# A change to a kernel

A Trainium2 kernel in raw Bass. Each change is traced through the code before it is run; then its result is given, and at the end why.

## The inputs

From the reference program:

~~~python
D_MODEL = 2048
BATCH = 1
SEQ = 256
DEPTH = 1
GRID_W = 64
D_ATTN = D_MODEL // 2
HEAD_DIM = 128
N_ATTN_HEADS = D_ATTN // HEAD_DIM
WIN_R = 8
WIN_C = 16
D_REC = D_MODEL - D_ATTN
REC_BLOCKS = 8
REC_BLOCK_W = D_REC // REC_BLOCKS
CONV_W = 4
C_RG = 8.0
D_IN_PROJ = 3 * D_ATTN + 2 * D_REC
D_FF = -(-8 * D_MODEL // (3 * 256)) * 256
D_PLE = 256
EPS = 1e-6
NEG_INF = -1e9
A_HEADS = D_MODEL // (2 * HEAD_DIM)
A_WIDTH = A_HEADS * HEAD_DIM
DILATED_PAIRS = ((128, 1), (512, 4), (2048, 16))
BLK = 128
ROPE_THETA = 500000.0
A_ROT_DIM = HEAD_DIM // 4
B_HEADS = D_MODEL // (2 * HEAD_DIM)
MLA_Q_RANK = D_MODEL // 4
MLA_KV_RANK = D_MODEL // 4
MLA_NOPE = 128
MLA_ROPE = 64
MLA_V = 128
B_WIDTH = B_HEADS * MLA_V
MIX_WIDTH = A_WIDTH + B_WIDTH
IN_SPLITS = [A_WIDTH, 2 * A_WIDTH, 3 * A_WIDTH, 3 * A_WIDTH + MLA_Q_RANK,
             3 * A_WIDTH + MLA_Q_RANK + MLA_KV_RANK]
IN_COLS = 3 * A_WIDTH + MLA_Q_RANK + MLA_KV_RANK + MLA_ROPE
PEER_HEADS = 8
PEER_N_KEYS = 128
def setup_inputs(seed=0):
    out = dict(first_inputs(seed))
    for name, value in second_inputs(seed + 1).items():
        if name != "x":
            out[name + "_2"] = value
    return out
def setup_inputs(seed=0):
    import zlib
    import numpy as np
    out = dict(_drawn_inputs(seed))
    spreads = {}
    factors = {'b_rg_a': 8.0, 'b_rg_i': 6.383, 'g_ple_pre': 3.607}
    for name, (base, spread) in spreads.items():
        noise = np.random.default_rng([zlib.crc32(name.encode()), seed]).standard_normal(out[name].shape)
        drawn = base * np.exp(spread * noise) if base else spread * noise
        out[name] = __import__('jax').numpy.asarray(drawn.astype(out[name].dtype))
    for name, factor in factors.items():
        out[name] = (out[name] * factor).astype(out[name].dtype)
    return out
~~~

## The kernel

This version passes the check below. Parts that the changes do not touch are left out, as marked.

~~~python
from contextlib import ExitStack, contextmanager
import numpy as np
import concourse.bass as bass
from concourse import mybir
ALU = mybir.AluOpType
ACT = mybir.ActivationFunctionType
AXX = mybir.AxisListType.X
F32 = mybir.dt.float32
F32R = mybir.dt.float32r
I32 = mybir.dt.int32
U32 = mybir.dt.uint32
P = 128
S = 256
T = S // P
D = 2048
# ... lines 16 to 24 left out
KF = FF // P
# ... lines 26 to 41 left out
BAND = 512
CH = 2048
SLOTS = 8
DOWN = KF
# ... lines 46 to 48 left out
ADA_EARLY = 1
ADA_DOWN = ADA_EARLY + KF // 4
ADA_FFN = ADA_DOWN + 7
# ... lines 52 to 61 left out
def down_ada_ends(g):
    return next(m for m in range(DOWN) if (g - ADA_DOWN + 1) * KD <= down_ada(m).stop)
# ... lines 64 to 91 left out
def build_program(nc, io):
    PLAN, N_CHUNKS = stream_plan()
    with ExitStack() as ctx:
# ... lines 95 to 101 left out
        def sem(name):
            if name not in sems:
                sems[name] = ctx.enter_context(nc.semaphore(name))
            return sems[name]
        ring = sb("ring", [P, SLOTS * CH])
        resid = sb("resid", [P, T, D])
        nat = sb("nat", [P, T, D])
# ... lines 109 to 122 left out
        st = sb("st", [P, 32])
        stats = sb("stats", [P, T, 4, 6])
        mv = sb("mv", [P, T, 2])
# ... lines 126 to 130 left out
        bank = [ctx.enter_context(nc.psum_tensor(f"bank{i}", [P, BAND], F32)) for i in range(8)]
# ... lines 132 to 239 left out
        ple_dram = nc.dram_tensor("ple_dram", [P, T * D], F32).ap()
        gelu_dram = nc.dram_tensor("gelu_dram", [P, NEB * S], F32).ap()
        mod_dram = nc.dram_tensor("mod_dram", [6, D], F32).ap()
# ... lines 243 to 245 left out
        for n in ("x_in", "cols_in", "consts_in", "bias_in", "rg_in", "bias_masked", "dve_step", "act_step",
                  "pool_step", "ones_set", "rms_in", "root_out", "hn_ready", "xr_padded",
                  "conv_done", "gates", "gates_taken", "gates_ready", "rec_b2", "rec_root",
                  "rec_scan", "rec_sum", "rec_sq", "row_in", "ssq_in", "resid_piece", "silu_done",
                  "ada_used", "ada_rounded", "ada_sum", "ada_rowsum", "mod_ready", "mod_b_in", "mod_out",
# ... lines 251 to 254 left out
                  "topk_exp_in", "topk_exp_out", "modc_ready", "softplus_in", "softplus_exp",
                  "hid_hi", "hid_ready", "chosen", "gate_summed", "dots_summed", "x_normed",
                  "pproj_in", "pproj_in2", "ple_copied", "ple_stored", "heads_summed", "rec_hi_out",
# ... lines 258 to 264 stand in the diff
        SPLIT_DOWN = SPLIT_GU + 2 * KF
        SPLIT_PG = SPLIT_DOWN + DOWN
        SPLIT_P2 = SPLIT_PG + 16
        SPLIT_PQ, SPLIT_EXP = SPLIT_P2 + P2_N, SPLIT_P2 + P2_N + 16
        assert SPLIT_EXP == N_CHUNKS and SPLIT_P2 == PLAN["lat"]["chunk"]
# ... lines 270 to 272 left out
        def wait_multiplied(eng, phase, j, it=0, per=0):
# ... lines 274 to 280 left out
        def ada_bank(g):
            return bank[0 if isinstance(g, int) and ADA_DOWN - 1 <= g < ADA_DOWN + 3 else 4]
        def wait_bank(pe, phase, o, it=0, per=0):
# ... lines 284 to 286 left out
        def loop(eng, n):
            return eng.Fori(0, n)
        class Steps:
# ... lines 290 to 301 left out
            def loop(self, n, per):
                with self.eng.Fori(0, n) as it:
                    start, self.off = self.n, it * per
                    yield it
                    assert self.n == start + per, (self.n - start, per)
                self.off = 0
                self.n = start + n * per
# ... lines 309 to 423 left out
        class PacedDVE:
# ... lines 425 to 468 left out
            def low(self, h):
# ... lines 470 to 479 left out
                v.scalar_tensor_tensor(out=self.lo[:, h, :], in0=bank[7][:, 0:S],
                                       scalar=self.gain_of(h), in1=self.hi[:, h, :].bitcast(F32), op0=ALU.mult,
                                       op1=ALU.subtract).then_inc(sem(f"{kind}_lo"), 1)
# ... lines 483 to 520 left out
        def mod_hi(a, steps, name, k, hi):
            ps = bank[4 + k % 4][:, 0:S]
            a.wait_ge(sem("x_turned"), TURN_AT[name] + k + 1)
            if k % 2:
                if k >= 2:
                    a.wait_ge(sem("x_lo_out"), TURN_AT[name] + k - 1)
# ... lines 527 to 531 left out
        def mod_lo(v, steps, name, k, hi, lo):
            v.wait_ge(sem("x_hi_out"), TURN_AT[name] + k + 1)
            if k % 2 == 0:
                if k >= 2:
                    v.wait_ge(sem("x_lo_out"), TURN_AT[name] + k - 1)
                steps.link(v.tensor_scalar(pT[:, 0, :], bank[4 + k % 4][:, 0:S], modc[:, 0, k:k + 1], modc[:, 1, k:k + 1],
                                           ALU.mult, ALU.add))
            v.tensor_tensor(lo[:, k, :], pT[:, k % 2, :], hi[:, k, :].bitcast(F32), ALU.subtract).then_inc(
                sem("x_lo_out"), 1)
        def split_turn_lo(v, name, n, hi, lo, scale):
            for k in range(n):
                v.wait_ge(sem("x_hi_out"), TURN_AT[name] + k + 1)
                v.scalar_tensor_tensor(out=lo[:, k, :], in0=bank[4 + k % 4][:, 0:S], scalar=scale(k),
                                       in1=hi[:, k, :].bitcast(F32), op0=ALU.mult, op1=ALU.subtract).then_inc(
                    sem("x_lo_out"), 1)
            v.wait_ge(sem("x_lo_out"), TURN_AT[name] + n)
        @block.sync
        def _(sp_):
# ... lines 550 to 590 left out
            def gateup_round(it, loads):
                for j in range(8):
                    if j < loads:
                        sp_.wait_ge(multiplied, SPLIT_GU + j + 1 + 8 * it)
# ... lines 595 to 632 left out
            sp_.dma_start(mod_rows_u[0:1, :], io["b_ada"][:, G2 * D:(G2 + 1) * D]).then_inc(sem("mod_u_in"), 16)
# ... lines 634 to 640 left out
            sp_.wait_ge(sem("mod_ready"), ADA_G)
# ... lines 642 to 645 left out
            for n in range(2 * T):
                ts, cs = slice(n // 2 * P, (n // 2 + 1) * P), slice(n % 2 * D // 2, (n % 2 + 1) * D // 2)
                sp_.wait_ge(sem("out_ready"), n + 1)
                sp_.dma_start(io["out"][0, ts, cs], resid[:, n // 2, cs]).then_inc(sem("out_done"), 16)
            sp_.wait_ge(sem("out_done"), 16 * 2 * T)
        @block.tensor
        def _(pe):
# ... lines 653 to 677 left out
            for k in range(KD):
                ks = slice(k * P, (k + 1) * P)
                pe.wait_ge(sem("x_lo_out"), TURN_AT["n1"] + k + 1)
# ... lines 681 to 744 left out
            def ada_sum(g, hi=ada_hi, lo=ada_lo):
                pe.wait_ge(sem("ada_sum"), g + 1)
                pe.matmul(ada_bank(g)[:, 0:ADA_W], ones_r, hi, start=True, stop=False)
                pe.matmul(ada_bank(g)[:, 0:ADA_W], ones_r, lo, start=False, stop=True).then_inc(sem("ada_rowsum"), 1)
# ... lines 749 to 758 left out
            for n in range(N_IN + 13, N_IN + 16):
                m = wout_chunk(n, (0,))
                if n % 2:
# ... lines 762 to 769 stand in the diff
            def gateup_round(it, first=False):
                for j in range(8):
                    if j == 1:
                        ada_sum(ADA_EARLY - 1 + it)
# ... lines 774 to 777 left out
                    pe.wait_ge(sem("hi_ready" if high_first else "lo_ready"), SPLIT_GU + j + 1 + 8 * it)
                    wait_bank(pe, "gateup", j, it, 8)
                    if high_first:
# ... lines 781 to 783 left out
                        wait_lo(pe, SPLIT_GU + j)
# ... lines 785 to 789 left out
                    for k in range(KD):
                        ks = slice(k * P, (k + 1) * P)
                        if first and j == 0:
                            pe.wait_ge(sem("x_lo_out"), TURN_AT["h3"] + k + 1)
# ... lines 794 to 801 left out
            pe.wait_ge(sem("mod_ready"), ADA_DOWN - 1)
            def down_chunk(m, halves=range(T), between=None):
                half, q, c = m // (2 * HID_Q), m // 2 % HID_Q, 2 * (m // (2 * HID_Q)) + m % 2
                high_first = m == DOWN - 1 and 0 in halves
                if 0 in halves:
                    pe.wait_ge(sem("hi_ready" if high_first else "lo_ready"), SPLIT_DOWN + m + 1)
                    pe.wait_ge(sem("hid_ready"), half * HID_Q + q + 1)
                    if q == 0 and half:
                        pe.wait_ge(sem("mod_ready"), ADA_DOWN + 3)
# ... lines 811 to 815 left out
                for k in range(4):
                    if k == 2 and between:
                        between()
                    ks = slice(k * BAND, (k + 1) * BAND)
                    for t in halves:
                        ts = slice(t * P, (t + 1) * P)
# ... lines 822 to 825 left out
            def down_sums(m):
                if m == 2:
                    pe.wait_ge(taken, out_no("down", 0))
                    ada_sum(ADA_DOWN - 1)
                for g in range(ADA_DOWN, ADA_FFN - 1):
                    if m == down_ada_ends(g):
                        if g >= ADA_DOWN + 3:
                            pe.wait_ge(taken, out_no("down", 4))
                        ada_sum(g)
            for m in range(DOWN - 3):
                down_chunk(m, between=lambda: down_sums(m)).then_inc(multiplied, 1)
            for m in range(DOWN - 3, DOWN):
                i = down_chunk(m, (0,))
                if m >= DOWN - 2:
                    i.then_inc(sem("down_half"), 1)
# ... lines 841 to 849 stand in the diff
                    m = pe.transpose(bank[4 + k % 4][:, t * P:(t + 1) * P], resid[:, t, k * P:(k + 1) * P], ident[:, :])
                m.then_inc(sem("x_turned"), 1)
            def n4_next(k):
                pe.wait_ge(sem("x_lo_out"), TURN_AT["n4"] + k + 1)
# ... lines 854 to 867 left out
                                    of_half(n4_lo, 4 * q), q == 0, q == 3, halves,
                                    each=(lambda k: n4_next(4 * q + k)) if c == 0 else None)
            for k in range(4):
# ... lines 871 to 876 stand in the diff
                    ada_sum(ADA_FFN)
# ... lines 878 to 886 stand in the diff
            def x2_next(k):
                pe.wait_ge(sem("x_lo_out"), TURN_AT["n5"] + k + 1)
                if k + 4 < KD:
                    x2_turn(k + 4)
            def x2_chunk(i, phase, j, each=None, between=None):
                c, q = j // 4, j % 4
                wait_lo(pe, SPLIT_P2 + i)
                if q == 0:
                    wait_bank(pe, phase, 2 * c + 1)
                moving_chunk(SPLIT_P2 + i, lambda t: out_bank(phase, 2 * c + t), of_half(x2_hi, 4 * q),
                             of_half(x2_lo, 4 * q), q == 0, q == 3, between=between, each=each).then_inc(multiplied, 1)
            def lat_turn(k):
                pe.wait_ge(sem("lat_ready"), 1 + k // KL)
                if k >= 4:
                    pe.wait_ge(sem("x_lo_out"), TURN_AT["n6"] + k - 3)
# ... lines 902 to 904 left out
            def head_turn(e):
                turned, tv, ta = turn_sems("tq")
                if e == 0:
                    pe.wait_ge(sem("x_lo_out"), TURN_AT["n6"] + 2 * KL)
# ... lines 909 to 948 left out
            def lat_tokens(i, o, k0, between=None, each=None):
                wait_lo(pe, SPLIT_P2 + i)
# ... lines 951 to 1016 left out
            def kr_turn():
                pe.wait_ge(sem("kr_summed"), 1)
                pe.wait_ge(sem("x_lo_out"), TURN_AT["n6"] + 2 * KL)
                for t in range(T):
                    m = pe.transpose(bank[4][:, t * 64:(t + 1) * 64], krT[:, t * P:(t + 1) * P], ident[0:64, 0:64])
                m.then_inc(sem("kr_turned"), 1)
# ... lines 1023 to 1030 left out
            pe.wait_ge(sem("x_lo_out"), TURN_AT["n6"] + 2 * KL)
# ... lines 1032 to 1042 left out
            def wo_a_chunk(j):
                c, q = j // 2, j % 2
                wait_lo(pe, SPLIT_P2 + OA_AT + j)
# ... lines 1046 to 1054 left out
            def wo_b_chunk(b, halves=range(T), between=None):
                c, q = OB_ORDER[b]
                if 0 in halves:
                    wait_lo(pe, SPLIT_P2 + OB_AT + b)
# ... lines 1059 to 1088 left out
            for it in range(2):
# ... lines 1090 to 1096 left out
                for j in range(8):
# ... lines 1098 to 1108 left out
                    for k in range(KD):
# ... lines 1110 to 1114 left out
                        if n == SPLIT_PQ:
                            pe.wait_ge(sem("x_lo_out"), TURN_AT["h2"] + k + 1)
# ... lines 1117 to 1150 left out
            pe.wait_ge(sem("mod_ready"), ADA_G)
            def values_of_block(j, it, start=False, stop=False):
# ... lines 1153 to 1155 left out
                for t in reversed(range(T)):
                    if start and t == 0:
                        pe.wait_ge(sem("gelu_done"), NEB)
                    for c in range(D // BAND):
                        ts = slice((j % 2) * S + t * P, (j % 2) * S + (t + 1) * P)
                        cs = slice(c * BAND, (c + 1) * BAND)
# ... lines 1162 to 1170 left out
            for t in range(T):
                for j in range(NEB - PARTS, NEB):
# ... lines 1173 to 1176 left out
                    for c in range(D // BAND):
                        ts = slice((j % 2) * S + t * P, (j % 2) * S + (t + 1) * P)
                        cs = slice(c * BAND, (c + 1) * BAND)
# ... lines 1180 to 1185 left out
        def _(a):
# ... lines 1187 to 1204 left out
            def upper_in(n):
                a.wait_ge(raw_loaded[n % RAW], 16 * (n // RAW + 1))
                if n >= PARTS:
                    a.wait_ge(multiplied, n - PARTS + 1)
                a.activation(ffn_hi[n % PARTS], ffn_raw[n % RAW], ACT.Copy).then_inc(sem("hi_ready"), 1)
            def ada_upper(g, acc=ada_acc, hi=ada_hi):
                a.wait_ge(sem("ada_used"), ADA_SLOTS + KD * g + KD)
                a.wait_ge(sem("ada_rowsum"), g + 1)
                a.activation(hi, acc, ACT.Copy).then_inc(sem("ada_rounded"), 1)
# ... lines 1214 to 1218 left out
            a.activation(resid[:, 1, :], nat[:, 1, :], ACT.Square, accum_out=st[:, 1:2]).then_inc(sem("x_normed"), 1)
# ... lines 1220 to 1332 left out
            for i in range(4, 13):
# ... lines 1334 to 1339 left out
                upper_in(N_IN + 3 + i)
                if i == 10:
                    ada_upper(0)
            def mixed_squares(n, t, c):
                a.wait_ge(sem("mixed_piece"), n + 1)
                a.activation(bank[5][:, :], mixed1[:, t, c * BAND:(c + 1) * BAND], ACT.Square,
                             accum_out=ssq[:, t, c:c + 1]).then_inc(sem("mixed_sq"), 1)
                a.wait_ge(sem("mixed_sq"), n + 1)
# ... lines 1348 to 1350 left out
            def resid_squares(n0, halves=range(T), junk=bank[6][:, :]):
                for t in halves:
                    for c in range(4):
                        a.wait_ge(sem("resid_piece"), n0 + t * 4 + c + 1)
                        if n0 + t + c:
                            a.wait_ge(sem("ssq_in"), n0 + t * 4 + c)
# ... lines 1357 to 1362 stand in the diff
                root(t, 2 + t, 1)
                resid_squares(0, (t,))
                root(t, 2 + t, 1)
# ... lines 1366 to 1373 stand in the diff
                wait_multiplied(a, "gateup", j - PARTS, it, 8)
                a.activation(ffn_hi[j % PARTS], ffn_raw[j % RAW], ACT.Copy).then_inc(sem("hi_ready"), 1)
            def gated(it, uppers):
                for j in range(4):
# ... lines 1378 to 1381 left out
                    for c in (2 * j, 2 * j + 1):
                        if c == 7:
                            ada_upper(ADA_EARLY + it)
# ... lines 1385 to 1399 left out
            with loop(a, KF // 4 - 1) as it:
# ... lines 1401 to 1408 left out
            for m in range(4, DOWN):
                if m % 2 == 0 and 2 <= m // 2 < 2 * HID_Q:
                    hidden_hi(m // 2)
# ... lines 1412 to 1418 stand in the diff
                a.wait_ge(raw_loaded[j % RAW], 16 * ((SPLIT_PG + j) // RAW + 1))
                wait_multiplied(a, "pgate", j - PARTS)
                a.activation(ffn_hi[j % PARTS], ffn_raw[j % RAW], ACT.Copy).then_inc(sem("hi_ready"), 1)
            def down_squares(t):
                for c in (2, 3):
                    if t == 0:
                        a.wait_ge(sem("down_half"), c - 1)
                    else:
                        wait_multiplied(a, "down", DOWN - 4 + c)
# ... lines 1428 to 1452 left out
                    n4_upper(4 * q + k)
            pgate_upper(4)
# ... lines 1455 to 1460 stand in the diff
                elif t == 0:
                    a.wait_ge(sem("pgate_half"), 1)
# ... lines 1463 to 1466 left out
            for j in range(4, 16):
# ... lines 1468 to 1474 left out
                if j == 13:
                    ada_upper(ADA_FFN)
            def n5_half(t, first, last):
                a.wait_ge(sem("root_taken"), 5 + t)
                a.activation(nat[:, t, first:last], resid[:, t, first:last], ACT.Identity, scale=st[:, 16 + t:17 + t],
                             bias=st[:, 26 + t:27 + t]).then_inc(sem("hn_ready"), 1)
# ... lines 1481 to 1483 left out
            upper_in(SPLIT_P2)
# ... lines 1485 to 1489 left out
            root(0, 2, 1)
            root(1, 3, 1)
# ... lines 1492 to 1505 stand in the diff
                    wait_multiplied(a, "lat", 4 * c + 3)
                    ps = out_bank("lat", 2 * c + t)
# ... lines 1508 to 1537 left out
            for i in range(4, P2_N - 3):
# ... lines 1539 to 1555 left out
                if i == 16:
                    a.wait_ge(sem("kr_turned"), 1)
                    a.activation(rot[:, :, 8 * 64:9 * 64], bank[4][:, 0:T * 64].rearrange("p (t c) -> p t c", t=T),
                                 ACT.Copy).then_inc(sem("kr_out"), 1)
# ... lines 1560 to 1598 left out
            a.activation(nat[:, 0, :], resid[:, 0, :], ACT.Square, bias=st[:, 29:30], accum_out=st[:, 31:32]).then_inc(
# ... lines 1600 to 1691 left out
        def _(v):
# ... lines 1693 to 1731 left out
            def lower_in(n, part=None):
                v.wait_ge(sem("hi_ready"), n + 1)
                cs = slice(0, CH) if part is None else slice(part * CH // 2, (part + 1) * CH // 2)
                i = v.tensor_tensor(raw_lo[n % RAW][:, cs], ffn_raw[n % RAW][:, cs], ffn_hi[n % PARTS][:, cs].bitcast(F32),
                                    ALU.subtract)
                if part == 0:
                    mark(i)
                else:
                    i.then_inc(sem("lo_ready"), 1)
# ... lines 1741 to 1743 left out
            for k in range(KD):
                v.wait_ge(sem("x_hi_out"), TURN_AT["n1"] + k + 1)
                v.scalar_tensor_tensor(out=x1_lo[:, k, :], in0=bank[4 + k % 4][:, 0:S], scalar=x_gain(k),
                                       in1=x1_hi[:, k, :].bitcast(F32), op0=ALU.mult, op1=ALU.subtract).then_inc(
                    sem("x_lo_out"), 1)
# ... lines 1749 to 1856 left out
            for b in range(RB):
# ... lines 1858 to 1860 left out
                v.scalar_tensor_tensor(out=rec1_lo[:, b, :], in0=recH[:, b * S:(b + 1) * S], scalar=gain("g_rec_out")(b),
                                       in1=rec1_hi[:, b, :].bitcast(F32), op0=ALU.mult, op1=ALU.subtract).then_inc(
# ... lines 1863 to 1868 left out
            def ada(k, g, ring_=ada_ring, acc=ada_acc):
                s = k % ADA_SLOTS
                v.wait_ge(ada_loaded[s // 2], 16 * (KD // ADA_SLOTS) * g + 16 * (k // ADA_SLOTS + 1))
                if k == 0:
                    if not isinstance(g, int) or g:
                        v.wait_ge(sem("ada_sum"), g)
# ... lines 1875 to 1880 left out
            def ada_end(g, acc=ada_acc, hi=ada_hi, lo=ada_lo):
                v.wait_ge(sem("ada_rounded"), g + 1)
                v.wait_ge(sem("ada_rowsum"), g + 1)
                v.tensor_tensor(lo, acc, hi.bitcast(F32), ALU.subtract).then_inc(sem("ada_sum"), 1)
            def ada_row(g):
                v.wait_ge(sem("ada_rowsum"), g + 2)
                v.wait_ge(sem("mod_b_in"), 16 * g + 16)
                v.tensor_tensor(mod_row[0:1, :], ada_bank(g)[0:1, 0:ADA_W], mod_row[0:1, :], ALU.add).then_inc(
                    sem("mod_ready"), 1)
# ... lines 1890 to 1892 left out
            def mixed_in(n, t, c):
                o = 8 + 2 * c + t
                if t == 0 and c >= 2:
                    v.wait_ge(sem("mixed_half"), c - 1)
                else:
                    wait_multiplied(v, "wout", 9 + 2 * c)
                v.wait_ge(taken, out_no("wout", 8) + n)
                cs = slice(c * BAND, (c + 1) * BAND)
                v.scalar_tensor_tensor(out=mixed1[:, t, cs], in0=wout_bank(o)[:, :], scalar=st[:, 22 + t:23 + t],
# ... lines 1902 to 1907 stand in the diff
                rms_n[0] += 1
                v.tensor_scalar(st[:, t:t + 1], st[:, t:t + 1], 1.0 / D, EPS, ALU.mult, ALU.add).then_inc(sem("rms_in"), 1)
# ... lines 1910 to 1913 left out
            lower_in(N_IN + 8)
            mean_roots(1)
            v.memset(conv_tmp[:, :, :], 0.0).then_inc(sem("zeros_set"), 1)
            lower_in(N_IN + 9)
            some_ada(4)
            lower_in(N_IN + 10)
            some_ada(8)
            lower_in(N_IN + 11)
            some_ada(12)
            lower_in(N_IN + 12)
# ... lines 1924 to 1954 stand in the diff
                ps = out_bank("gateup", c)
                if c % 2 == 0:
# ... lines 1957 to 1965 left out
            def ffn_lower(j, it=0):
                v.wait_ge(sem("hi_ready"), SPLIT_GU + j + 1 + 8 * it)
                v.tensor_tensor(raw_lo[j % RAW], ffn_raw[j % RAW], ffn_hi[j % PARTS].bitcast(F32), ALU.subtract)\
                    .then_inc(sem("lo_ready"), 1)
            def gateup_round(it, first=False, last=False):
                for c in range(8):
# ... lines 1972 to 1976 left out
                    if c == 1:
                        ada_row(ADA_EARLY - 1 + it)
# ... lines 1979 to 1984 left out
                ada_end(ADA_EARLY + it)
            def down_lower(m):
                v.wait_ge(sem("hi_ready"), SPLIT_DOWN + m + 1)
                v.tensor_tensor(raw_lo[m % RAW], ffn_raw[m % RAW], ffn_hi[m % PARTS].bitcast(F32), ALU.subtract)\
                    .then_inc(sem("lo_ready"), 1)
            def hidden_lo(n):
                v.wait_ge(sem("hid_hi"), n + 1)
                v.tensor_tensor(hid_part(n)[:, 1], hid_raw[n % HID_Q], hid_part(n)[:, 0].bitcast(F32),
                                ALU.subtract).then_inc(sem("hid_ready"), 1)
# ... lines 1994 to 1996 left out
            with steps.loop(KF // 4 - 2, 4) as it:
                gateup_round(it + 1)
            gateup_round(KF // 4 - 1, last=True)
            for m in range(3, DOWN):
                if m % 2 == 0 and 2 <= m // 2 < 2 * HID_Q:
                    hidden_lo(m // 2)
                if 2 * HID_Q + 6 <= m < 2 * HID_Q + 10:
                    o = m - 2 * HID_Q - 6
                    cs = slice(o // 2 * BAND, (o // 2 + 1) * BAND)
                    v.wait_ge(taken, out_no("down", o) + 1)
                    v.wait_ge(sem("row_in"), 16 * (T + 3))
                    mark(v.tensor_tensor(nat[:, o % 2, cs], nat[:, o % 2, cs], aux[:, 1, cs], ALU.mult))
                if m == 3:
                    ada_row(ADA_DOWN - 1)
# ... lines 2011 to 2017 stand in the diff
                    if not ended or ADA_DOWN + i // KD == ended[0]:
                        ada(i % KD, ADA_DOWN + i // KD)
                if m < DOWN - 3:
                    down_lower(m)
                for g in ended:
                    ada_end(g)
                    for i in down_ada(m):
                        if ADA_DOWN + i // KD > g:
                            ada(i % KD, ADA_DOWN + i // KD)
            for g in range(ADA_DOWN, ADA_FFN - 1):
                if down_ada_ends(g) + 3 >= DOWN:
                    ada_row(g)
            def pgate_lower(j):
                v.wait_ge(sem("hi_ready"), SPLIT_PG + j + 1)
                v.tensor_tensor(raw_lo[j % RAW], ffn_raw[j % RAW], ffn_hi[j % PARTS].bitcast(F32), ALU.subtract)\
                    .then_inc(sem("lo_ready"), 1)
# ... lines 2034 to 2040 left out
            def down_taken(t, c):
                cs = slice(c * BAND, (c + 1) * BAND)
                v.wait_ge(sem("down_sq"), 2 * t + c - 1)
                v.tensor_tensor(nat[:, t, cs], down_bank(2 * c + t)[:, :], aux[:, 1, cs], ALU.mult).then_inc(taken, 1)
            def add_piece(t, c):
                cs = slice(c * BAND, (c + 1) * BAND)
                v.scalar_tensor_tensor(out=resid[:, t, cs], in0=nat[:, t, cs], scalar=st[:, 16 + t:17 + t],
                                       in1=resid[:, t, cs], op0=ALU.mult, op1=ALU.add).then_inc(sem("resid_piece"), 1)
            def down_scale(t):
# ... lines 2050 to 2052 left out
                one_root(t, D, EPS, st[:, t:t + 1], lambda: down_taken(t, 3))
                v.wait_ge(taken, out_no("down", 6 + 2 * t))
            n4_gain = gain("g_ple_pre")
            def n4_lower(k):
                v.wait_ge(sem("x_hi_out"), TURN_AT["n4"] + k + 1)
# ... lines 2058 to 2068 stand in the diff
            add_piece(1, 0)
            add_piece(1, 1)
            for q in range(4):
# ... lines 2072 to 2075 left out
                pgate_lower(1 + q)
            v.wait_ge(sem("ssq_in"), 16)
            link(v.tensor_copy(st[:, 0:1], st[:, 4:5]))
# ... lines 2079 to 2084 stand in the diff
                v.wait_ge(taken, out_no("pgate", 2 * c + t) + 1)
                link(v.tensor_tensor(nat[:, t, s], nat[:, t, s], ple[:, t, s], ALU.mult))
                link(v.tensor_tensor_reduce(ple[:, t, s], nat[:, t, s], nat[:, t, s], 1.0, 0.0, ALU.mult, ALU.add,
                                            ssq[:, t, c:c + 1]))
            def gated_row(c, t):
                s = slice(c * BAND, (c + 1) * BAND)
                mark(v.tensor_tensor(nat[:, t, s], nat[:, t, s], aux[:, 0, s], ALU.mult))
            for j in range(4, 16):
                if j % 4 == 3:
                    for t in range(T):
                        gated_piece(j // 4 - 1, t)
# ... lines 2096 to 2102 stand in the diff
                    ada(2 * (j - 5), ADA_FFN)
                    ada(2 * (j - 5) + 1, ADA_FFN)
                if j == 13:
                    ada_end(ADA_FFN)
            ada_row(ADA_FFN)
            lower_in(SPLIT_P2)
# ... lines 2109 to 2111 left out
            def joined(t):
                wait()
                link(v.scalar_tensor_tensor(out=resid[:, t, :], in0=nat[:, t, :], scalar=st[:, 16 + t:17 + t],
                                            in1=resid[:, t, :], op0=ALU.mult, op1=ALU.add))
                for c in range(4):
                    mark(v.bn_stats(stats[:, t, c, :], resid[:, t, c * BAND:(c + 1) * BAND]))
                wait()
                link(v.bn_aggr(mv[:, t, :], stats[:, t, :, :].rearrange("p c s -> p (c s)")))
            def normed(t):
                link(v.tensor_scalar(st[:, 26 + t:27 + t], mv[:, t, 0:1], st[:, 16 + t:17 + t], -1.0, ALU.mult, ALU.mult))
                v.memset(mxs[:, 0, 0:1], 0.0).then_inc(sem("root_taken"), 1)
            gated_sum(0)
            one_root(0, D, EPS, st[:, 0:1], lambda: gated_row(3, 0))
            joined(0)
            gated_sum(1)
            one_root(0, 1.0, EPS_LN, mv[:, 0, 1:2],
                     lambda: one_root(1, D, EPS, st[:, 1:2], lambda: gated_row(3, 1)))
            normed(0)
# ... lines 2130 to 2137 stand in the diff
                        mark(v.bn_stats(stats[:, t, c, :], resid[:, t, c * BAND:(c + 1) * BAND]))
                wait()
                for t in range(t0, tn):
                    mark(v.bn_aggr(mv[:, t, :], stats[:, t, :, :].rearrange("p c s -> p (c s)")))
                wait()
                rms_n[0] += 1
                v.tensor_scalar(st[:, 0:2], mv[:, :, 1:2].rearrange("p t o -> p (t o)"), EPS_LN, None, ALU.add)\
# ... lines 2145 to 2147 left out
            def layer_normed(dst, t):
                return v.tensor_scalar(dst[:, t, :], resid[:, t, :], mv[:, t, 0:1], st[:, 16 + t:17 + t],
                                       ALU.subtract, ALU.mult)
            v.wait_ge(sem("modc_ready"), 1)
            for q in range(4):
                for k in range(4 * q, 4 * q + 4):
                    mod_lo(v, steps, "n5", k, x2_hi, x2_lo)
                lower_in(SPLIT_P2 + 1 + q)
# ... lines 2156 to 2172 left out
            def lat_lower(k):
                v.wait_ge(sem("x_hi_out"), TURN_AT["n6"] + k + 1)
                v.scalar_tensor_tensor(out=lat_lo[:, k, :], in0=bank[4 + k % 4][:, 0:S], scalar=lat_gain(k),
                                       in1=lat_hi[:, k, :].bitcast(F32), op0=ALU.mult, op1=ALU.subtract).then_inc(
                    sem("x_lo_out"), 1)
# ... lines 2178 to 2214 left out
            def add_a(c, t):
                cs = slice(c * BAND, (c + 1) * BAND)
# ... lines 2217 to 2221 left out
            def add_b(c, t):
                cs = slice(c * BAND, (c + 1) * BAND)
# ... lines 2224 to 2230 left out
                v.scalar_tensor_tensor(out=nat[:, t, cs], in0=wo_b_bank(c, t)[:, :], scalar=st[:, 22 + t:23 + t],
                                       in1=gain_row[:, cs], op0=ALU.mult, op1=ALU.mult).then_inc(taken, 1)
# ... lines 2233 to 2240 left out
            for i in range(3, P2_N - 3):
# ... lines 2242 to 2247 left out
                if i == 10:
# ... lines 2249 to 2251 left out
                    v.memset(mxs[:, 0, 0:1], 0.0).then_inc(sem("kr_summed"), 1)
                if i == 17:
                    v.wait_ge(sem("kr_out"), 1)
                    v.wait_ge(sem("mod_out"), 16 * ADA_U)
# ... lines 2256 to 2332 left out
            v.tensor_scalar(nat[:, 1, 0:D // 2], resid[:, 1, 0:D // 2], mv[:, 1, 0:1], st[:, 17:18],
                            ALU.subtract, ALU.mult).then_inc(sem("h2_ready"), 1)
# ... lines 2335 to 2356 left out
            def lower(j, it=0):
                v.wait_ge(sem("hi_ready"), SPLIT_EXP + j + 1 + PARTS * it)
                v.tensor_tensor(part_lo[j % PARTS], raw[j % RAW],
                                part_hi[j % PARTS].bitcast(F32), ALU.subtract).then_inc(sem("lo_ready"), 1)
# ... lines 2361 to 2372 left out
            def shifted():
                val4 = tk_val.rearrange("p t h k -> p (t h) k")
                v.tensor_tensor(tk_abf[:, 0].rearrange("p t h k -> p (t h) k"), val4,
                                val4[:, :, 0:1].to_broadcast([P, T * 2, 16]), ALU.subtract).then_inc(
# ... lines 2377 to 2491 left out
            def coefficients_lo(q, it=0):
                v.wait_ge(sem("coef_hi_ready"), q + 1 + PARTS // 2 * it)
                v.tensor_tensor(coef_lo[:, q % 2, :], weight_in[:, q % 2, :], coef_hi[:, q % 2, :].bitcast(F32),
                                ALU.subtract).then_inc(sem("coef_ready"), 1)
            for j in range(WOVEN, NEB):
# ... lines 2497 to 2507 left out
                if i in (KD + 2, 2 * KD + 2, 3 * KD + 2, 4 * KD + 2):
# ... lines 2509 to 2511 left out
                    v.tensor_tensor(mod_rows_u[0:1, at:at + ADA_W], ada_bank(g)[0:1, 0:ADA_W],
                                    mod_rows_u[0:1, at:at + ADA_W], ALU.add).then_inc(sem("mod_ready"), 1)
# ... lines 2514 to 2525 left out
            for t in range(T):
# ... lines 2527 to 2533 left out
                for half in range(2):
                    cs = slice(half * D // 2, (half + 1) * D // 2)
                    v.scalar_tensor_tensor(out=resid[:, t, cs], in0=result[:, t, cs], scalar=st[:, 16 + t:17 + t],
                                           in1=last_rows[2][:, cs], op0=ALU.mult, op1=ALU.add).then_inc(
                        sem("out_ready"), 1)
        @block.gpsimd
        def _(g_):
# ... lines 2541 to 2558 left out
            for half in range(2):
                q = slice(GRID_W * half, GRID_W * (half + 1))
# ... lines 2561 to 2569 left out
            def row_in(dst, name, s, dram=None):
                src = io["rows"][ROW_NAMES.index(name):ROW_NAMES.index(name) + 1, :] if dram is None else dram
                g_.dma_start(dst, src.to_broadcast([P, D])).then_inc(s, 16)
            g_.wait_ge(multiplied, N_IN)
            for t in range(T):
                g_.dma_start(resid[:, t, :], io["x"][0, t * P:(t + 1) * P, :]).then_inc(sem("row_in"), 16)
            g_.wait_ge(multiplied, N_IN + 8)
            row_in(aux[:, 0, :], "g_mix_post", sem("row_in"))
            def mod_piece(g):
                at = bass.ds(g * ADA_W, ADA_W) if not isinstance(g, int) else slice(g * ADA_W, (g + 1) * ADA_W)
                flat = mod_dram.rearrange("(o m) d -> o (m d)", o=1)
                if not isinstance(g, int):
                    g_.wait_ge(sem("mod_out"), 16 * g)
                    g_.nop(nofuse=True)
                g_.dma_start(mod_row[0:1, :], io["b_ada"][:, at]).then_inc(sem("mod_b_in"), 16)
                g_.wait_ge(sem("mod_ready"), g + 1)
                g_.nop(nofuse=True)
                g_.dma_start(flat[:, at], mod_row[0:1, :]).then_inc(sem("mod_out"), 16)
            mod_piece(0)
            with loop(g_, ADA_DOWN + 1) as it:
# ... lines 2590 to 2599 stand in the diff
                    g_.dma_start(modc[:, n, :], mod_dram[m].rearrange("(k p) -> p k", p=P)).then_inc(
                        sem("modc_in"), 16)
            mod_piece(ADA_FFN)
            g_.wait_ge(sem("mod_out"), 16 * ADA_U)
            g_.dma_start(masks.rearrange("p m t k -> p (m t k)"), io["masks"]).then_inc(sem("misc_in"), 16)
            g_.dma_start(subk.rearrange("p a k -> p (a k)"), io["subk"]).then_inc(sem("sk_in"), 16)
            g_.wait_ge(multiplied, SPLIT_P2)
            row_in(gain_row, None, sem("rows_in"), mod_dram[G1:G1 + 1, :])
            g_.wait_ge(sem("x_hi_out"), TURN_AT["n5"] + KD)
            g_.wait_ge(sem("x_lo_out"), TURN_AT["n5"] + KD)
# ... lines 2610 to 2615 left out
            for n in range(ZERO_PIECES):
                g_.wait_ge(multiplied, SPLIT_P2 + QK_AT + 2 * n)
# ... lines 2618 to 2621 left out
            g_.wait_ge(multiplied, SPLIT_P2 + OB_AT)
# ... lines 2623 to 2651 left out
            g_.wait_ge(sem("mod_ready"), ADA_G)
# ... lines 2653 to 2748 left out
~~~

## The check

Each version is built for the chip and then run in the instruction-level simulator with its race detector on. The run must end, and the outputs must be finite and agree with the reference within bounds. A version can fail by a data race, a semaphore race, a deadlock, NaN or inf, wrong values, a read of memory that it has not written, or a refusal by the build. The simulator fills memory that was never written with NaN and refuses most reads of bytes that still belong to an earlier tile.

## Change 1, to the kernel above

~~~diff
--- before.py
+++ after.py
@@ -258,7 +258,7 @@
                   "rec_lo_out", "means", "means_ready", "root_taken", "pproj_done", "mixed_half",
                   "mixed_piece", "mixed_sq", "h3_normed", "yg_gelu", "mod_u_in", "mod_u_out",
                   "down_half", "down_sq", "pgate_half", "wo_half", "x_turned", "x_hi_out",
-                  "x_lo_out", "kr_summed", "kr_turned", "kr_out"):
+                  "x_lo_out", "h3_first", "hn_first", "kr_summed", "kr_turned", "kr_out"):
             sem(n)
         raw_loaded = [sem(f"raw_loaded{i}") for i in range(RAW)]
         SPLIT_GU = N_IN + N_WOUT
@@ -762,8 +762,11 @@
                     m.then_inc(sem("mixed_half"), 1)
             for n in range(N_IN + 13, N_IN + 16):
                 wout_chunk(n, (1,)).then_inc(multiplied, 1)
-            pe.wait_ge(sem("h3_normed"), 2 * T)
             def h3_turn(k):
+                if k % 4 == 0:
+                    pe.wait_ge(sem("h3_first"), T + (T if k else 0))
+                if k == 8:
+                    pe.wait_ge(sem("h3_normed"), T)
                 for t in range(T):
                     m = pe.transpose(bank[4 + k % 4][:, t * P:(t + 1) * P], nat[:, t, k * P:(k + 1) * P], ident[:, :])
                 m.then_inc(sem("x_turned"), 1)
@@ -841,9 +844,7 @@
             for m in range(DOWN - 3, DOWN):
                 i = down_chunk(m, (1,))
                 i.then_inc(multiplied, 1)
-                if m == DOWN - 3:
-                    ada_sum(ADA_FFN - 1)
-            pe.wait_ge(sem("mod_ready"), ADA_FFN)
+            pe.wait_ge(sem("mod_ready"), ADA_FFN - 1)
             def n4_turn(k):
                 pe.wait_ge(sem("resid_piece"), 8 + 4 + k // 4 + 1)
                 for t in range(T):
@@ -871,6 +872,8 @@
                 n4_turn(k)
             for j in range(13):
                 pgate_chunk(j).then_inc(multiplied, 1)
+                if j == 6:
+                    ada_sum(ADA_FFN - 1)
             for j in range(13, 16):
                 m = pgate_chunk(j, (0,))
                 if j == 13:
@@ -878,9 +881,13 @@
             m.then_inc(sem("pgate_half"), 1)
             for j in range(13, 16):
                 pgate_chunk(j, (1,)).then_inc(multiplied, 1)
-            pe.wait_ge(sem("hn_ready"), 3)
             pe.wait_ge(sem("mod_ready"), ADA_U)
             def x2_turn(k):
+                if k in (0, 4):
+                    pe.wait_ge(sem("hn_ready"), 1)
+                    pe.wait_ge(sem("hn_first"), k // 4 + 1)
+                if k == 8:
+                    pe.wait_ge(sem("hn_ready"), 2)
                 for t in range(T):
                     m = pe.transpose(bank[4 + k % 4][:, t * P:(t + 1) * P], nat[:, t, k * P:(k + 1) * P], ident[:, :])
                 m.then_inc(sem("x_turned"), 1)
@@ -1357,6 +1364,7 @@
                         i = a.activation(junk, resid[:, t, c * BAND:(c + 1) * BAND], ACT.Square,
                                          accum_out=ssq[:, t, c:c + 1])
                         i.then_inc(sem("ssq_in"), 1)
+            upper_in(SPLIT_GU)
             for t in range(T):
                 mixed_squares(4 + 2 * t, t, 2)
                 mixed_squares(5 + 2 * t, t, 3)
@@ -1366,8 +1374,6 @@
                 a.wait_ge(sem("root_taken"), 2 + t)
                 a.activation(nat[:, t, 1024:2048], resid[:, t, 1024:2048], ACT.Copy, scale=st[:, 16 + t:17 + t]).then_inc(
                     sem("h3_normed"), 1)
-                if t == 0:
-                    upper_in(SPLIT_GU)
             split_turn_hi(a, "h3", KD, h3_hi, gain("g_ffn_pre"))
             def ffn_upper(j, it=0):
                 a.wait_ge(raw_loaded[j % RAW], 16 * ((SPLIT_GU + j) // RAW + 1) + 32 * it)
@@ -1412,7 +1418,7 @@
                 if 2 * HID_Q + 2 <= m < 2 * HID_Q + 6:
                     down_out(m - 2 * HID_Q - 2)
                 down_upper(m)
-                for g in range(ADA_DOWN, ADA_FFN):
+                for g in range(ADA_DOWN, ADA_FFN - 1):
                     if m == down_ada_ends(g):
                         ada_upper(g)
             def pgate_upper(j):
@@ -1455,6 +1461,7 @@
             a.wait_ge(sem("down_sq"), 4)
             resid_squares(8, (1,), down_junk)
             root()
+            ada_upper(ADA_FFN - 1)
             def gate_out(c, t):
                 if c < 3:
                     wait_multiplied(a, "pgate", 4 * c + 3)
@@ -1492,14 +1499,11 @@
             n5_half(0, 0, D)
             upper_in(SPLIT_P2 + 1)
             root(1, 3, 1)
-            upper_in(SPLIT_P2 + 2)
             n5_half(1, D // 2, D)
             a.wait_ge(sem("modc_ready"), 1)
             for q in range(4):
                 x_uppers(q)
-                if q in (0, 2):
-                    upper_in(SPLIT_P2 + 3 + q // 2)
-            upper_in(SPLIT_P2 + 5)
+                upper_in(SPLIT_P2 + 2 + q)
             upper_in(SPLIT_P2 + 6)
             def lat_out(c):
                 for t in range(T):
@@ -1902,6 +1906,8 @@
                                        in1=mixed1[:, t, cs], op0=ALU.mult, op1=ALU.add).then_inc(taken, 1)
                 v.wait_ge(taken, out_no("wout", 8) + n + 1)
                 v.memset(mxs[:, 0, 0:1], 0.0).then_inc(sem("mixed_piece"), 1)
+            def mixed_row(t, c):
+                cs = slice(c * BAND, (c + 1) * BAND)
                 mark(v.tensor_tensor(nat[:, t, cs], mixed1[:, t, cs], aux[:, 0, cs], ALU.mult))
             def half_roots(t):
                 link(v.tensor_reduce(st[:, t:t + 1], ssq[:, t:t + 1, :], AXX, ALU.add))
@@ -1924,31 +1930,46 @@
             ada_end(0)
             v.wait_ge(sem("row_in"), 16 * (T + 1))
             mixed_in(0, 0, 0)
+            mixed_row(0, 0)
             mixed_in(1, 1, 0)
+            mixed_row(1, 0)
             lower_in(N_IN + 13)
             lower_in(N_IN + 14)
             mixed_in(2, 0, 1)
+            mixed_row(0, 1)
             mixed_in(3, 1, 1)
+            mixed_row(1, 1)
             lower_in(N_IN + 15)
-            for t in range(T):
-                mixed_in(4 + 2 * t, t, 2)
-                mixed_in(5 + 2 * t, t, 3)
-                if t == 1:
-                    lower_in(SPLIT_GU, 0)
+            def first_joined(t):
                 v.wait_ge(sem("mixed_sq"), 6 + 2 * t)
                 half_roots(t)
                 for c in range(4):
                     cs = slice(c * BAND, (c + 1) * BAND)
                     v.scalar_tensor_tensor(out=resid[:, t, cs], in0=nat[:, t, cs], scalar=st[:, 16 + t:17 + t],
                                            in1=resid[:, t, cs], op0=ALU.mult, op1=ALU.add).then_inc(sem("resid_piece"), 1)
-                if t == 1:
-                    lower_in(SPLIT_GU, 1)
+            def first_normed(t):
                 v.wait_ge(sem("ssq_in"), 4 * t + 4)
                 v.wait_ge(sem("resid_piece"), 4 * t + 4)
                 half_roots(t)
                 v.memset(mxs[:, 0, 0:1], 0.0).then_inc(sem("root_taken"), 1)
-                v.tensor_scalar(nat[:, t, 0:1024], resid[:, t, 0:1024], st[:, 16 + t:17 + t], None, ALU.mult).then_inc(
-                    sem("h3_normed"), 1)
+                for c in range(2):
+                    cs = slice(c * BAND, (c + 1) * BAND)
+                    v.tensor_scalar(nat[:, t, cs], resid[:, t, cs], st[:, 16 + t:17 + t], None, ALU.mult).then_inc(
+                        sem("h3_first"), 1)
+            mixed_in(4, 0, 2)
+            mixed_row(0, 2)
+            lower_in(SPLIT_GU, 0)
+            mixed_in(5, 0, 3)
+            mixed_row(0, 3)
+            first_joined(0)
+            mixed_in(6, 1, 2)
+            mixed_row(1, 2)
+            first_normed(0)
+            mixed_in(7, 1, 3)
+            mixed_row(1, 3)
+            first_joined(1)
+            lower_in(SPLIT_GU, 1)
+            first_normed(1)
             split_turn_lo(v, "h3", KD, h3_hi, h3_lo, gain("g_ffn_pre"))
             def summed(c, it):
                 wait_multiplied(v, "gateup", c, it, 8)
@@ -2011,7 +2032,7 @@
                 for g in range(ADA_DOWN, ADA_FFN):
                     if m == down_ada_ends(g) + 3:
                         ada_row(g)
-                ended = [g for g in range(ADA_DOWN, ADA_FFN) if m == down_ada_ends(g)]
+                ended = [g for g in range(ADA_DOWN, ADA_FFN - 1) if m == down_ada_ends(g)]
                 if m >= DOWN - 3:
                     down_lower(m)
                 for i in down_ada(m):
@@ -2058,11 +2079,10 @@
                 v.scalar_tensor_tensor(out=n4_lo[:, k, :], in0=bank[4 + k % 4][:, 0:S], scalar=n4_gain(k),
                                        in1=n4_hi[:, k, :].bitcast(F32), op0=ALU.mult, op1=ALU.subtract).then_inc(
                     sem("x_lo_out"), 1)
+            pgate_lower(0)
             down_scale(0)
             for c in range(4):
                 add_piece(0, c)
-            ada_row(ADA_FFN - 1)
-            pgate_lower(0)
             v.wait_ge(sem("ssq_in"), 12)
             link(v.tensor_reduce(st[:, 4:5], ssq[:, 0:1, :], AXX, ALU.add))
             down_scale(1)
@@ -2079,6 +2099,7 @@
             link(v.tensor_reduce(st[:, 1:2], ssq[:, 1:2, :], AXX, ALU.add))
             roots(D, EPS, dst=24)
             v.memset(mxs[:, 0, 0:1], 0.0).then_inc(sem("root_taken"), 1)
+            ada_end(ADA_FFN - 1)
             v.wait_ge(sem("ple_stored"), 32)
             def gated_piece(c, t):
                 s = slice(c * BAND, (c + 1) * BAND)
@@ -2096,7 +2117,9 @@
                         gated_row(j // 4 - 1, t)
                 if j > 4:
                     pgate_lower(j)
-                if j == 8:
+                if j == 9:
+                    ada_row(ADA_FFN - 1)
+                if j == 14:
                     v.wait_ge(sem("modc_in"), 32)
                     v.tensor_scalar(modc[:, 0, :], modc[:, 0, :], 1.0, None, ALU.add).then_inc(sem("modc_ready"), 1)
                 if 5 <= j < 13:
@@ -2130,8 +2153,10 @@
             joined(1)
             one_root(1, 1.0, EPS_LN, mv[:, 1, 1:2])
             normed(1)
-            v.tensor_scalar(nat[:, 1, 0:D // 2], resid[:, 1, 0:D // 2], mv[:, 1, 0:1], st[:, 17:18],
-                            ALU.subtract, ALU.mult).then_inc(sem("hn_ready"), 1)
+            for c in range(2):
+                cs = slice(c * BAND, (c + 1) * BAND)
+                v.tensor_scalar(nat[:, 1, cs], resid[:, 1, cs], mv[:, 1, 0:1], st[:, 17:18],
+                                ALU.subtract, ALU.mult).then_inc(sem("hn_first"), 1)
             def layer_stats(n, t0=0, tn=T, stats_done=False):
                 for t in range(t0, tn) if not stats_done else ():
                     for c in range(4):
@@ -2590,10 +2615,12 @@
                 mod_piece(it + 1)
             row_in(aux[:, 1, :], "g_ffn_post", sem("row_in"))
             row_in(aux[:, 0, :], "g_ple_post", sem("row_in"))
-            with loop(g_, ADA_FFN - ADA_DOWN - 2) as it:
+            with loop(g_, ADA_FFN - ADA_DOWN - 3) as it:
                 mod_piece(it + ADA_DOWN + 2)
             g_.wait_ge(sem("hid_ready"), 2 * HID_Q)
             g_.dma_start(ple.rearrange("p t c -> p (t c)"), ple_dram).then_inc(sem("ple_stored"), 16)
+            g_.wait_ge(sem("mod_out"), 16 * (ADA_FFN - 1))
+            mod_piece(ADA_FFN - 1)
             g_.wait_ge(sem("mod_out"), 16 * ADA_FFN)
             with nc.allow_non_contiguous_dma(reason="two short vectors by channel"):
                 for n, m in enumerate((SC1, SH1)):
~~~

### Trace

1. The diff, hunk by hunk.
- Names: semaphores `h3_first` and `hn_first` are added.
- PE `h3_turn`: one wait on `h3_normed` >= 2*T becomes waits inside the function; it reads `nat`, writes banks 4 to 7.
- PE down tail: `ada_sum(ADA_FFN - 1)` leaves, and the `mod_ready` wait drops by one.
- PE pgate: that sum comes back after chunk 6.
- PE `x2_turn`: waits on `hn_ready` and `hn_first`.
- ACT: `upper_in(SPLIT_GU)` moves ahead of the t loop; `ada_upper(ADA_FFN - 1)` moves past `root()`; the uppers around n5 are respaced.
- DVE: `mixed_row` is split from `mixed_in`; the join and norm stages interleave; the first half of each norm goes in 512-column pieces on `h3_first`.
- DVE: `ada_end` and `ada_row` of `ADA_FFN - 1` move into pgate, `pgate_lower(0)` moves up, the `modc_in` wait moves to j == 14.
- DVE: the n5 half for t = 1 becomes two pieces on `hn_first`.
- Pool: the loop is one shorter, with an explicit `mod_piece(ADA_FFN - 1)` after the ple load.

2. Constants. FF = 22*256 = 5632, so KF = 44, ADA_DOWN = 12, ADA_FFN = 19, DOWN = 44, T = 2. Group ADA_FFN - 1 is 18.

3. Who signals `h3_first`? Only `first_normed(t)`: `for c in range(2)` ... `v.tensor_scalar(nat[:, t, cs], ...).then_inc(sem("h3_first"), 1)`. DVE runs `first_normed(0)` and then, later, `first_normed(1)`. The values are: 1 for t0 columns 0:512, 2 for t0 512:1024, 3 for t1 0:512, 4 for t1 512:1024.

4. Does each turn wait for what it reads? The wait is `pe.wait_ge(sem("h3_first"), T + (T if k else 0))` when k % 4 == 0.
- k = 8: `h3_first` >= 4 and `h3_normed` >= 2, both ACT halves, so 1024:2048 is written in both t.
- k = 4: value 4, so t1 512:1024 is written.
- k = 0: value T + 0 = 2. The body then transposes t = 0 and t = 1, reading `nat[:, 1, 0:128]`, whose norm write is increment 3. Turns 1 to 3 have no wait of their own and read `nat[:, 1, 128:512]`, the same piece.

5. Does another wait on PE's path cover increment 3? Before the turns PE runs the second halves of wout chunks 13 to 15, which need weights and rec data, not the norm. The `lo_ready` count of SPLIT_GU comes from `lower_in(SPLIT_GU, 1)`, which DVE issues before `first_normed(1)`, so even that wait would not cover it. `h3_normed` is waited for only at k == 8. The calls to `h3_turn` are in left-out lines, but the function waits inside itself, and the old wait for 4 on `h3_normed` (two DVE and two ACT increments) is gone. `x_lo_out` follows the turns and cannot precede them.

6. How far apart are value 2 and increment 3? After `first_normed(0)` DVE runs `mixed_in(7)`, two `mixed_row` or join stages, and `half_roots(1)` twice with an ACT round trip, and `resid_squares` between. PE is released at value 2 and transposes `nat[:, 1, 0:512]` while that region still holds `mixed1 * aux` products that DVE is still to read and then to overwrite. The memory is initialised, so this is not an unwritten read. The read by PE and the later write by DVE have no order between them. TensorE and VectorE are independent instruction streams, as the Trainium skill's architecture overview says, joined only by semaphores.

7. Does the DVE interleaving itself hold? The `mixed_in` order is still 0 to 7, so the `taken` counts match. ACT takes roots as joined 0, normed 0, joined 1, normed 1, which is DVE's order. `mixed_squares(6)` needs `mixed_piece` 7, given before `first_normed(0)`. ACT's junk writes to banks 5 and 6 already ran in the passing code while the t = 1 outputs were untaken, so those outputs cannot sit there. Closed.

8. Can the early `lower_in(SPLIT_GU, 0)` block? It needs `upper_in(SPLIT_GU)`, now ahead of ACT's t loop, which waits for wout chunks on PE; none of these waits for `mixed_in(5)` in the printed lines. Closed as far as printed.

9. Group 18. DVE finishes its products in the down loop. `ended` is empty at its end, so all its `ada` calls run. ACT `ada_upper(18)` follows `root()`; DVE `ada_end(18)` raises `ada_sum` to 19; PE `ada_sum(18)` after chunk 6 writes bank 4. All n4 readers of bank 4 are past, since `n4_next` waited through k = 15 during chunks 0 to 3. `ada_row(18)` at j == 9 reads it before `ada_end(19)` at j == 13 lets PE write bank 4 again. `ada(0, 19)` at j == 5 finds `ada_sum` at 19. Consistent.

10. Pool pieces: 0, then 13 trips for 1 to 13, then 19 - 12 - 3 = 4 trips for 14 to 17, then 18 and 19. The wait for 16*18 precedes reuse of `mod_row`, and `modc` loads after 16*19. DVE's `ple_stored` wait needs only the load placed before piece 18. The counts agree. What `ple` overlays is left out, so its earlier load stays open.

11. `pgate_lower(0)` before `down_scale(0)` needs ACT's `pgate_upper(0)` ahead of the matching root; those ACT lines are left out, so this too stays open.

12. `x2_turn`: k = 0 needs `hn_ready` 1 (all of t0) and `hn_first` 1 (t1 0:512); k = 4 needs `hn_first` 2; k = 8 needs `hn_ready` 2. Each read is covered, unlike the h3 version, where the first threshold is one short.

13. Weighing: the h3 fault needs no hidden line and comes earlier in the run than the open points of the down and pgate stages. A turn released at 2 reads a piece signalled at 3. The forecast is that the race detector reports PE's read of `nat[:, 1, 0:512]` against DVE's unordered write, ahead of any comparison of values.

Verdict before the run: it fails with a data race (chance of passing: 4 in 100).

### Result

The version failed with a data race.

~~~text
PsumBankConflict: PSUM bank conflict (core 0): PE WRITE(bank5) and the earlier Activation WRITE(bank5) both use PSUM bank 5, partitions 0-31, and nothing orders them: the earlier instruction is Activation instruction #237 and engine PE is only synchronized with Activation instructions through #235.
Prior Instruction I-10730 : ACT Activation wait:S[mixed_piece]>=7 out=[dt.float32@bank5_set:[[512, 128], [1, 512]], dt.float32@ssq_set+6:[[8, 128], [1, 1]]] in=[dt.float32@big_set+5120:[[11264, 128], [1, 512]], 0, 1, 0] func=ActivationFunctionType.Square  update:S[mixed_sq]++1
Current Instruction I-3264 :  PE Matmult out=[dt.float32@bank5_set:[[512, 128], [1, 128]]] in=[dt.float32@ident_set:[[128, 128], [1, 128]], dt.float32@nat_set+128:[[4096, 128], [1, 128]]] start_tensor_calc=True stop_tensor_calc=True is_transpose=True tile_size=(128, 128) tile_position=(0, 0) 
~~~

## Trying a fix

Steps 4 to 6 found the release at 2. The message shows its PSUM side: `nat_set+128` into bank5 is turn k = 1, t = 0, unordered with the `mixed_piece` >= 7 Square, Activation #237; PE knows only #235. Threshold 3 follows DVE's `ssq_in` >= 8, covering both.

~~~diff
--- before.py
+++ after.py
@@ -765,5 +765,5 @@
             def h3_turn(k):
                 if k % 4 == 0:
-                    pe.wait_ge(sem("h3_first"), T + (T if k else 0))
+                    pe.wait_ge(sem("h3_first"), T + (T if k else 1))
                 if k == 8:
                     pe.wait_ge(sem("h3_normed"), T)
~~~

Value 3 comes from `first_normed(1)`, after DVE waited for `mixed_sq` 8 and `ssq_in` 8. ACT's junk writes to banks 5 and 6 and the write of `nat[:, 1, 0:512]` are then past; k = 4 still waits for 4. `x2_turn` has no such short count. No wait for PE stands before value 3, so no cycle is seen. The moved group 18, its bank 4 and the unprinted `pgate_upper(0)` are the remaining risks. Chance of passing: 80 in 100.

The patched version passed the check.

The run confirms that threshold 3 cures the race in the simulator; the patched version was not run on a chip. The staging by pieces stays, and turns 0 to 3 give up only a start before the first t = 1 piece. No hunk was tested alone. The forecast's "No wait for PE stands before value 3" is false: `mixed_in(7, 1, 3)` waits for wout outputs, which PE issues before the turns.

## Why change 1 failed

The rule is the message's, and the Trainium skill's PSUM page agrees: two engines on one bank and quadrant need an order between them, even when one of them writes scratch that nobody reads. Before the change, the wait for 2 * T on `h3_normed` gave that order, since it included DVE's t = 1 norm, which followed the last squares. A chip would be harmed if the accesses meet, with an error and mostly dropped ACT writes.

The trace in hindsight. The verdict of a data race was right, but step 13 named the wrong pair as the one to be reported. Step 4 decided the verdict: the threshold of 2 against increment 3. The pair in step 13, PE's read of `nat[:, 1, 0:512]` against DVE's write, is a second effect of the same wait, and the patched version orders both.

Step 7 is false where it says "Closed" on the junk writes: it compared them only with untaken outputs and left out the released turns. Its own fact, `mixed_piece` 7 before `first_normed(0)`, led there.

Steps 8, 10 and 11 leaned on left-out lines. The patched version passed with those parts unchanged, which settles their doubts for the simulator only.

To carry over. When one wait is split into staged thresholds, map each value to its increment and check every tile read by the code that the value releases, and also every other engine's use, scratch writes included, of the PSUM banks which that code writes and which the old, later wait had ordered.
